# Expert stage rework: token-id scatter matrices, half-width down projection and scatter, group gather split over two pairs, pools resized

A Trainium2 kernel in Tile, reviewed for correctness before it was run.

## The reference

~~~python
import math
import jax, jax.numpy as jnp
from jax import lax
import numpy as np
D_MODEL = 1024
BATCH = 1
SEQ = 512
DEPTH = 1
POOL_WINDOWS = (2, 4, 8, 16)
N_POOL_GROUPS = len(POOL_WINDOWS)
POOL_WIDTH = D_MODEL // 2
POOL_GROUP = POOL_WIDTH // N_POOL_GROUPS
N_HEADS = 4
HEAD_DIM = D_MODEL // 16
V_HEAD_DIM = 2 * HEAD_DIM
QK_WIDTH = N_HEADS * 2 * HEAD_DIM
ATTN_WIDTH = N_HEADS * V_HEAD_DIM
Q_BLOCK = 128
OFF_POOL = 0
OFF_Q = OFF_POOL + POOL_WIDTH
OFF_K = OFF_Q + QK_WIDTH
OFF_V = OFF_K + QK_WIDTH
OFF_GP = OFF_V + ATTN_WIDTH
OFF_GA = OFF_GP + D_MODEL
IN_WIDTH = OFF_GA + D_MODEL
N_GROUPS = 4
EXPERTS_PER_GROUP = 8
N_EXPERTS = N_GROUPS * EXPERTS_PER_GROUP
TOP_K = 2
D_EXPERT = D_MODEL // 2
ROW_BLOCK = 512
EPS = 1e-6
kernel_name = "hybrid_pool_diffattn_hmoe_block"
def rmsnorm(x, g):
    xf = x.astype(jnp.float32)
    y = xf * lax.rsqrt(jnp.mean(xf * xf, axis=-1, keepdims=True) + EPS)
    return (y * g.astype(jnp.float32)).astype(x.dtype)
def lambda_init(layer):
    return 0.8 - 0.6 * math.exp(-0.3 * layer)
def alibi_slopes():
    return jnp.asarray([2.0 ** (-8.0 * (h + 1) / N_HEADS) for h in range(N_HEADS)], jnp.float32)
def pool_mixer(u, w_grp, scale):
    B, S, C = u.shape
    uf = u.astype(jnp.float32)
    c0 = jnp.concatenate([jnp.zeros((B, 1, C), jnp.float32), jnp.cumsum(uf, axis=1)], axis=1)
    t = jnp.arange(S)
    outs = []
    for g, w in enumerate(POOL_WINDOWS):
        sl = slice(g * POOL_GROUP, (g + 1) * POOL_GROUP)
        cg = c0[:, :, sl]
        upper = cg[:, 1:]
        lower = jnp.pad(cg[:, :S + 1 - w], ((0, 0), (w - 1, 0), (0, 0)))
        cnt = jnp.minimum(t + 1, w).astype(jnp.float32)[None, :, None]
        outs.append((upper - lower) / cnt - uf[:, :, sl])
    d = jnp.stack(outs, axis=2).astype(u.dtype)
    y = jnp.einsum('bsgc,gcd->bsgd', d, w_grp).reshape(B, S, POOL_WIDTH)
    return y * scale
def diff_attention(q, k, v, q_g, k_g, lam, subln_g, lam_init):
    B, S = q.shape[0], q.shape[1]
    qf = rmsnorm(q.astype(jnp.float32), q_g) * (HEAD_DIM ** -0.5)
    kf = rmsnorm(k.astype(jnp.float32), k_g)
    slopes = alibi_slopes()
    nb = S // Q_BLOCK
    kpos = jnp.arange(S)
    qb = qf.reshape(B, nb, Q_BLOCK, N_HEADS, 2, HEAD_DIM).transpose(1, 0, 2, 3, 4, 5)
    def block(args):
        qblk, i = args
        qpos = i * Q_BLOCK + jnp.arange(Q_BLOCK)
        dist = (qpos[:, None] - kpos[None, :]).astype(jnp.float32)
        bias = jnp.where(dist[None] >= 0, -slopes[:, None, None] * dist[None], -jnp.inf)
        s = jnp.einsum('bqhmd,bkhmd->bhmqk', qblk, kf) + bias[None, :, None]
        p = jax.nn.softmax(s, axis=-1)
        a = p[:, :, 0] - lam * p[:, :, 1]
        return jnp.einsum('bhqk,bkhe->bqhe', a.astype(v.dtype), v)
    o = lax.map(block, (qb, jnp.arange(nb)))
    o = o.transpose(1, 0, 2, 3, 4).reshape(B, S, N_HEADS, V_HEAD_DIM)
    o = rmsnorm(o, subln_g) * (1.0 - lam_init)
    return o.reshape(B, S, ATTN_WIDTH)
def hier_moe(hn, w_rg, b_rg, w_re, b_re, w_gate, w_up, w_down):
    N, D = hn.shape
    pg = jax.nn.softmax((hn @ w_rg).astype(jnp.float32) + b_rg.astype(jnp.float32), axis=-1)
    p_top, g_idx = lax.top_k(pg, 1)
    le = ((hn @ w_re).astype(jnp.float32) + b_re.astype(jnp.float32)).reshape(N, N_GROUPS, EXPERTS_PER_GROUP)
    le_sel = jnp.take_along_axis(le, g_idx[:, :, None], axis=1)[:, 0]
    pe = jax.nn.softmax(le_sel, axis=-1)
    pv, e_idx = lax.top_k(pe, TOP_K)
    wts = p_top * pv / jnp.sum(pv, axis=-1, keepdims=True)
    eid = (g_idx * EXPERTS_PER_GROUP + e_idx).reshape(-1)
    tok = jnp.repeat(jnp.arange(N, dtype=jnp.int32), TOP_K)
    wflat = wts.reshape(-1)
    M = N * TOP_K
    order = jnp.argsort(eid)
    s_eid, s_tok, s_w = eid[order], tok[order], wflat[order]
    counts = jnp.bincount(eid, length=N_EXPERTS)
    padded = (counts + ROW_BLOCK - 1) // ROW_BLOCK * ROW_BLOCK
    pend = jnp.cumsum(padded)
    pstart = pend - padded
    start = jnp.cumsum(counts) - counts
    dest = pstart[s_eid] + jnp.arange(M) - start[s_eid]
    n_blocks = -(-M // ROW_BLOCK) + N_EXPERTS
    P = n_blocks * ROW_BLOCK
    slot_tok = jnp.zeros((P,), jnp.int32).at[dest].set(s_tok)
    slot_w = jnp.zeros((P,), jnp.float32).at[dest].set(s_w)
    block_eid = jnp.minimum(jnp.searchsorted(pend, jnp.arange(n_blocks) * ROW_BLOCK, side='right'), N_EXPERTS - 1)
    def expert_block(args):
        toks, wb, e = args
        xb = hn[toks]
        hdn = jax.nn.silu(xb @ w_gate[e]) * (xb @ w_up[e])
        return (hdn @ w_down[e]) * wb[:, None].astype(hn.dtype)
    yb = lax.map(expert_block, (slot_tok.reshape(n_blocks, ROW_BLOCK), slot_w.reshape(n_blocks, ROW_BLOCK), block_eid))
    return jnp.zeros((N, D), hn.dtype).at[slot_tok].add(yb.reshape(P, D))
def setup_inputs(seed: int = 0) -> dict:
    key = jax.random.key(seed)
    ks = jax.random.split(key, 24)
    f32 = jnp.float32
    nrm = lambda k, shape, fan: jax.random.normal(k, shape, f32) * (fan ** -0.5)
    gain = lambda k, shape: 1.0 + 0.02 * jax.random.normal(k, shape, f32)
    L = DEPTH
    return {
        "x": jax.random.normal(ks[0], (BATCH, SEQ, D_MODEL), f32),
        "norm1_g": gain(ks[1], (L, D_MODEL)),
        "w_in": nrm(ks[2], (L, D_MODEL, IN_WIDTH), D_MODEL),
        "pool_w": nrm(ks[3], (L, N_POOL_GROUPS, POOL_GROUP, POOL_GROUP), POOL_GROUP),
        "pool_scale": gain(ks[4], (L, POOL_WIDTH)),
        "w_pool_up": nrm(ks[5], (L, POOL_WIDTH, D_MODEL), POOL_WIDTH),
        "q_norm_g": gain(ks[6], (L, HEAD_DIM)),
        "k_norm_g": gain(ks[7], (L, HEAD_DIM)),
        "lambda_q1": 0.1 * jax.random.normal(ks[8], (L, HEAD_DIM), f32),
        "lambda_k1": 0.1 * jax.random.normal(ks[9], (L, HEAD_DIM), f32),
        "lambda_q2": 0.1 * jax.random.normal(ks[10], (L, HEAD_DIM), f32),
        "lambda_k2": 0.1 * jax.random.normal(ks[11], (L, HEAD_DIM), f32),
        "subln_g": gain(ks[12], (L, V_HEAD_DIM)),
        "w_attn_up": nrm(ks[13], (L, ATTN_WIDTH, D_MODEL), ATTN_WIDTH),
        "w_out": nrm(ks[14], (L, D_MODEL, D_MODEL), D_MODEL),
        "norm2_g": gain(ks[15], (L, D_MODEL)),
        "w_router_group": nrm(ks[16], (L, D_MODEL, N_GROUPS), D_MODEL),
        "b_router_group": 0.01 * jax.random.normal(ks[17], (L, N_GROUPS), f32),
        "w_router_expert": nrm(ks[18], (L, D_MODEL, N_EXPERTS), D_MODEL),
        "b_router_expert": 0.01 * jax.random.normal(ks[19], (L, N_EXPERTS), f32),
        "w_expert_gate": nrm(ks[20], (L, N_EXPERTS, D_MODEL, D_EXPERT), D_MODEL),
        "w_expert_up": nrm(ks[21], (L, N_EXPERTS, D_MODEL, D_EXPERT), D_MODEL),
        "w_expert_down": nrm(ks[22], (L, N_EXPERTS, D_EXPERT, D_MODEL), D_EXPERT),
    }
def reference(x, norm1_g, w_in, pool_w, pool_scale, w_pool_up, q_norm_g, k_norm_g, lambda_q1, lambda_k1,
              lambda_q2, lambda_k2, subln_g, w_attn_up, w_out, norm2_g, w_router_group, b_router_group,
              w_router_expert, b_router_expert, w_expert_gate, w_expert_up, w_expert_down):
    B, S, D = x.shape
    for l in range(DEPTH):
        lam_init = lambda_init(l)
        h = rmsnorm(x, norm1_g[l])
        proj = h @ w_in[l]
        u = proj[..., OFF_POOL:OFF_Q]
        q = proj[..., OFF_Q:OFF_K].reshape(B, S, N_HEADS, 2, HEAD_DIM)
        k = proj[..., OFF_K:OFF_V].reshape(B, S, N_HEADS, 2, HEAD_DIM)
        v = proj[..., OFF_V:OFF_GP].reshape(B, S, N_HEADS, V_HEAD_DIM)
        gate_p = jax.nn.sigmoid(proj[..., OFF_GP:OFF_GA])
        gate_a = jax.nn.sigmoid(proj[..., OFF_GA:IN_WIDTH])
        pool_out = pool_mixer(u, pool_w[l], pool_scale[l]) @ w_pool_up[l]
        lam = (jnp.exp(jnp.sum(lambda_q1[l].astype(jnp.float32) * lambda_k1[l].astype(jnp.float32)))
               - jnp.exp(jnp.sum(lambda_q2[l].astype(jnp.float32) * lambda_k2[l].astype(jnp.float32))) + lam_init)
        attn_out = diff_attention(q, k, v, q_norm_g[l], k_norm_g[l], lam, subln_g[l], lam_init) @ w_attn_up[l]
        x = x + (gate_p * pool_out + gate_a * attn_out) @ w_out[l]
        hn = rmsnorm(x, norm2_g[l]).reshape(B * S, D)
        x = x + hier_moe(hn, w_router_group[l], b_router_group[l], w_router_expert[l], b_router_expert[l],
                         w_expert_gate[l], w_expert_up[l], w_expert_down[l]).reshape(B, S, D)
    return x
_drawn_inputs = setup_inputs
def setup_inputs(seed=0):
    import zlib
    import numpy as np
    out = dict(_drawn_inputs(seed))
    spreads = {}
    factors = {'pool_scale': 11.037,
     'q_norm_g': 3.502,
     'k_norm_g': 5.683,
     'lambda_k1': 8.0,
     'lambda_q2': 8.0,
     'subln_g': 11.306,
     'b_router_group': 20.548,
     'b_router_expert': 16.386,
     'norm2_g': 4.089}
    for name, (base, spread) in spreads.items():
        noise = np.random.default_rng([zlib.crc32(name.encode()), seed]).standard_normal(out[name].shape)
        drawn = base * np.exp(spread * noise) if base else spread * noise
        out[name] = __import__('jax').numpy.asarray(drawn.astype(out[name].dtype))
    for name, factor in factors.items():
        out[name] = (out[name] * factor).astype(out[name].dtype)
    return out
~~~

## The kernel before

This version passed the check below.

Parts that the change does not touch are left out, as marked.

~~~python
import math
from contextlib import ExitStack
import concourse.bass as bass
import concourse.tile as tile
from concourse import mybir
from concourse.bass import ds
from concourse._compat import with_exitstack
F32 = mybir.dt.float32
F32R = mybir.dt.float32r
BF16 = mybir.dt.bfloat16
F16 = mybir.dt.float16
I32 = mybir.dt.int32
U32 = mybir.dt.uint32
AF = mybir.ActivationFunctionType
OP = mybir.AluOpType
AX = mybir.AxisListType
ET = mybir.EngineType
SEQ, D = 512, 1024
NT, ND = SEQ // 128, D // 128
H, HD = 4, 64
POOL_W = (2, 4, 8, 16)
OFF_POOL, OFF_Q, OFF_K, OFF_V, OFF_GP, OFF_GA = 0, 512, 1024, 1536, 2048, 3072
NG, EPG, NE = 4, 8, 32
DE = 512
CAP = 64
NOV = 16
EPS = 1e-6
LAM_INIT = 0.8 - 0.6 * math.exp(-0.3 * 0)
NEG = -1.0e30
HN_SCALE = 2.0 ** 10
W_SCALE = 2.0 ** 14
NBIG = 23
NSM = 6
WARM = 12
LEAD = 6
OUT_ORDER = ((0, 0), (1, 0), (0, 1), (2, 0), (1, 1), (3, 0), (2, 1), (3, 1))
STG = 2
PF = (6, 4, 3, 5)
P_OVER = 6
HOLD = 2
@with_exitstack
def hybrid_block_kernel(
    ctx: ExitStack,
    tc: tile.TileContext,
    x: bass.AP,
    norm1_g: bass.AP,
    w_in: bass.AP,
    pool_w: bass.AP,
    pool_scale: bass.AP,
    w_pool_up: bass.AP,
    q_norm_g: bass.AP,
    k_norm_g: bass.AP,
    lambda_q1: bass.AP,
    lambda_k1: bass.AP,
# ... lines 55 to 68 left out
):
# ... lines 70 to 74 left out
    const = ctx.enter_context(tc.tile_pool(name="const", bufs=1))
    tiny = ctx.enter_context(tc.tile_pool(name="tiny", bufs=3))
    big = ctx.enter_context(tc.tile_pool(name="big", bufs=NBIG))
    sm = ctx.enter_context(tc.tile_pool(name="sm", bufs=NSM))
    psum = ctx.enter_context(tc.tile_pool(name="psum", bufs=8, space=bass.MemoryType.PSUM))
    ctx.enter_context(tc.manual_schedule())
    names = iter(range(10 ** 6))
    def S(shape, dt=F32, name="s"):
        return big.tile(shape, dt, tag="S", name=f"{name}{next(names)}")
    def T(name="t"):
        return sm.tile([128, 512], F32, tag="T", name=f"{name}{next(names)}")
    def T_half(name):
        return sm.tile([128, 1024], F16, tag="T", name=f"{name}{next(names)}")
    def bank(name="b", shape=(128, 512)):
        return psum.tile(list(shape), F32, tag="B", name=f"{name}{next(names)}")
    def small(shape, tag, dt=F32, bufs=3):
        return tiny.tile(shape, dt, tag=tag, name=f"{tag}{next(names)}", bufs=bufs)
    mm = nc.tensor.matmul
    tt = nc.vector.tensor_tensor
    ts = nc.vector.tensor_scalar
    stt = nc.vector.scalar_tensor_tensor
    def f(ap):
        return ap.bitcast(F32)
    xt = [S([128, 2, D], name="x") for _ in range(2)]
    def x_tile(t):
        return xt[t // 2][:, t % 2, :]
    def load_x(t):
        nc.sync.dma_start(x_tile(t), x_rows[t * 128:(t + 1) * 128, :])
    def bcast(ap, n):
        return bass.AP(tensor=ap.tensor, offset=ap.offset, ap=[[0, 128], [1, n]])
    pieces = []
    for c0 in (OFF_Q, OFF_K, OFF_V, OFF_POOL, OFF_GP, OFF_GP + 512, OFF_GA):
        pieces += [(w_in, 0, c0), (w_in, 4, c0)]
    pieces += [(w_pool_up, 0, 0), (w_pool_up, 0, 512), (w_attn_up, 0, 0)]
    pieces += [(w_in, 0, OFF_GA + 512), (w_in, 4, OFF_GA + 512), (w_attn_up, 0, 512)]
    N_GEMM = len(pieces)
# ... lines 111 to 113 left out
    def stage_to(n):
        while n_loaded[0] < min(n, len(pieces)):
            i = n_loaded[0]
            w, k0, c0 = pieces[i]
            st = S([128, 4, 512], name="w")
            nc.sync.dma_start(st, w[k0 * 128:(k0 + 4) * 128, c0:c0 + 512].rearrange("(k p) c -> p k c", p=128))
            staged[i] = st
            n_loaded[0] += 1
    def split_to(n):
        while n_split[0] < min(n, 4 * len(pieces)):
            i, c = divmod(n_split[0], 4)
            if c == 0:
                stage_to(i + 1)
                ready[i] = (S([128, 4, 512], F32R, name="wh"), S([128, 4, 512], F32R, name="wl"))
            src, hi, lo = staged[i][:, c, :], ready[i][0][:, c, :], ready[i][1][:, c, :]
            if pieces[i][0] is w_in:
                g = g1c[:, pieces[i][1] + c:pieces[i][1] + c + 1]
                nc.scalar.mul(hi, src, g)
                stt(lo, src, g, f(hi), op0=OP.mult, op1=OP.subtract)
            else:
                nc.scalar.copy(hi, src)
                tt(lo, src, f(hi), op=OP.subtract)
            if c == 3:
                del staged[i]
                stage_to(i + STG)
            n_split[0] += 1
    g1c = const.tile([128, ND], F32, name="g1c")
    load_x(0)
    load_x(1)
    nc.sync.dma_start(g1c, bass.AP(tensor=norm1_g.tensor, offset=norm1_g.offset, ap=[[1, 128], [128, ND]]))
    stage_to(1)
    for t in range(2, NT):
        load_x(t)
    stage_to(2)
    jp = const.tile([128, 128], F32, name="jp")
    nc.gpsimd.iota(jp, pattern=[[1, 128]], base=0, channel_multiplier=-1, allow_small_or_imprecise_dtypes=True)
    ident = const.tile([128, 128], F32, name="ident")
    ts(ident, jp, 0.0, None, op0=OP.is_equal)
    ident_h = const.tile([128, 128], F16, name="ident_h")
    mhalf = const.tile([128, 8], F32, name="mhalf")
    nc.gpsimd.memset(mhalf, -0.5)
    def rsqrt(r, ms):
        nc.gpsimd.tensor_tensor(r, ms, mhalf[:, :ms.shape[-1]], op=OP.pow)
    qk_g = const.tile([128, 2], F32, name="qk_g")
    lam_v = T("lam_v")[:, :4 * HD].rearrange("p (i d) -> p i d", i=4)
    cols = const.tile([128, 8], F32, name="cols")
    wgrp = T("wgrp")[:, :512].rearrange("p (g d) -> p g d", g=4)
    wr = const.tile([128, ND, NG + NE], F32, name="wr")
    br = const.tile([128, NG + NE], F32, name="br")
    for i, g in enumerate((q_norm_g, k_norm_g)):
        for m in range(2):
            nc.sync.dma_start(qk_g[m * 64:(m + 1) * 64, i:i + 1],
                              bass.AP(tensor=g.tensor, offset=g.offset, ap=[[1, 64], [1, 1]]))
    stage_to(4)
    for i, v in enumerate((lambda_q1, lambda_k1, lambda_q2, lambda_k2)):
        nc.sync.dma_start(lam_v[:, i, :], bcast(v, HD))
    nc.sync.dma_start(cols[:, 0:4], bass.AP(tensor=pool_scale.tensor, offset=pool_scale.offset,
# ... lines 171 to 175 left out
    g2c = const.tile([128, ND], F32, name="g2c")
    g2p = const.tile([128, ND], F32, name="g2p")
    nc.sync.dma_start(g2p, bass.AP(tensor=norm2_g.tensor, offset=norm2_g.offset, ap=[[ND, 128], [1, ND]]))
    nc.sync.dma_start(g2c, bass.AP(tensor=norm2_g.tensor, offset=norm2_g.offset, ap=[[1, 128], [128, ND]]))
    nc.sync.dma_start(br[:, :NG], bcast(b_rg, NG))
    nc.sync.dma_start(br[:, NG:], bcast(b_re, NE))
    bias4 = S([128, H, SEQ], name="bias")
    rc = const.tile([128, 16], F32, name="rc")
    neglam = const.tile([128, 1], F32, name="neglam")
    dist = T("dist")[:, :SEQ]
    nc.gpsimd.iota(dist, pattern=[[-1, SEQ]], base=SEQ - 128, channel_multiplier=1,
                   allow_small_or_imprecise_dtypes=True)
# ... lines 188 to 190 left out
    def late_consts():
# ... lines 192 to 200 left out
        lsum = const.tile([128, 2], F32, name="lsum")
# ... lines 202 to 208 left out
    rst = const.tile([128, NT], F32, name="rst")
# ... lines 210 to 247 left out
    def qk_norm(b):
# ... lines 249 to 259 left out
        return qs
    def qk_transpose(qs, which, t):
        p = bank("tq", (128, 4, 128))
        for h in range(H):
# ... lines 264 to 364 left out
    def pool_group(g, b):
        w = POOL_W[g]
        PAD = 16
# ... lines 368 to 400 left out
    def after(n, fn):
        tasks.append((unit_no[0] + n, fn))
    bq = [bank("q") for _ in range(NT)]
    warm = bank("warm", (128, 4, 128))
    for j in range(WARM):
        mm(warm[:, j % 4, :], ident, ident, start=True, stop=True)
    xn = [h_norm(0), h_norm(1)]
    h_transpose(0, xn[0])
# ... lines 409 to 413 left out
    for t in range(NT):
        tok_unit(bq[t], 0, 0, t, hT, True, False)
        unit_no[0] += 1
        if t + 2 < NT:
            h_transpose(t + 2, xn[t + 2])
        else:
            split_to(4 + 2 * (t - 1))
    late_consts()
    split_to(8)
    def qk_done(b, which, t):
        qs = qk_norm(b)
        after(4, lambda: qk_transpose(qs, which, t))
    for t in range(NT):
        tok_unit(bq[t], 1, 1, t, hT, False, True)
        qk_done(bq[t], 0, t)
        tick()
    bk = [bank("k") for _ in range(NT)]
    for kh in range(2):
        for t in range(NT):
# ... lines 433 to 441 left out
    after(5, att_step)
    vv = S([128, NT, SEQ], name="v")
    bv = [bank("v") for _ in range(NT)]
    for kh in range(2):
        for t in range(NT):
# ... lines 447 to 450 left out
    def ch_group(i0, src2, evac):
        bs = [bank("g") for _ in range(4)]
        for kh in range(len(src2)):
            i = i0 + kh
# ... lines 455 to 459 left out
    def evac_u(g, b):
        gen = pool_group(g, b)
        next(gen)
        after(2, lambda: next(gen))
        after(4, lambda: next(gen))
    ch_group(6, hT, evac_u)
    gate_raw = {}
    def evac_gate(n):
        gate_raw[n] = S([128, 4, SEQ], name="gate")
        def go(blk, b):
            nc.scalar.copy(gate_raw[n][:, blk, :], b)
        return go
    ch_group(8, hT, evac_gate(0))
    ch_group(10, hT, evac_gate(1))
# ... lines 474 to 478 left out
    def evac_pool(n):
        def go(blk, b):
            tt(gate_raw[n][:, blk, :], b, gate_raw[n][:, blk, :], op=OP.mult)
        return go
    def evac_attn(n):
        def go(blk, b):
            if blk == 0:
                merged[n] = (S([128, 4, SEQ], F32R, name="mh"), S([128, 4, SEQ], F32R, name="ml"))
            m = T("m")[:, :SEQ]
            tt(m, b, gate_raw[2 + n][:, blk, :], op=OP.mult)
            tt(m, m, gate_raw[n][:, blk, :], op=OP.add)
            hi, lo = merged[n]
            nc.scalar.copy(hi[:, blk, :], m)
            tt(lo[:, blk, :], m, f(hi[:, blk, :]), op=OP.subtract)
        return go
    sigmoid(0)
    ch_group(14, [yT], evac_pool(0))
# ... lines 496 to 500 left out
    ch_group(16, [oT], evac_attn(0))
    gate_raw[3] = S([128, 4, SEQ], name="gate")
    def evac_ga1(blk, b):
        nc.scalar.activation(gate_raw[3][:, blk, :], b, AF.Sigmoid)
    ch_group(17, hT, evac_ga1)
    stage_to(len(pieces))
    acc = [S([128, 2, D], name="acc") for _ in range(2)]
    def acc_t(t):
        return acc[t // 2][:, t % 2, :]
    for t in range(2):
        nc.sync.dma_start(acc[t], x_rows[t * 256:(t + 1) * 256, :].rearrange("(t p) d -> p t d", p=128))
# ... lines 512 to 514 left out
    for e in range(0, NE, 2):
        for w in "guq" if e == NE - 2 else "gud":
            for part in range(4 if w == "q" else 2):
                for par in range(2):
                    order.append((w, e + par, part))
    e_next = [0]
    def expert_ap(w, e, half):
        e = ds(e, 1) if isinstance(e, int) else e
        if w == "q":
            return w_down[e].rearrange("e (p j) n -> p (e j) n", j=4)[:, :, 256 * half:256 * (half + 1)]
        if w == "d":
            return w_down[e].rearrange("e (p j) n -> p (e j) n", j=4)[:, 2 * half:2 * half + 2, :]
        src = w_gate if w == "g" else w_up
        return src[e].rearrange("e (p j) n -> p (e j) n", j=8)[:, 4 * half:4 * half + 4, :]
    def prefetch(n):
        for _ in range(n):
            if e_next[0] < len(order):
                key = order[e_next[0]]
                e_next[0] += 1
                st = S({"d": [128, 2, 1024], "q": [128, 4, 256]}.get(key[0], [128, 4, 512]), name="e")
                nc.sync.dma_start(st, expert_ap(*key))
                ew[key] = st
    hn = []
    iota_g = const.tile([128, NG], F32, name="iota_g")
    nc.gpsimd.iota(iota_g, pattern=[[-1, NG]], base=NG, channel_multiplier=0, allow_small_or_imprecise_dtypes=True)
    iota_u = const.tile([128, NE], F32, name="iota_u")
    nc.gpsimd.iota(iota_u, pattern=[[1, NE]], base=0, channel_multiplier=0, allow_small_or_imprecise_dtypes=True)
    slot1 = const.tile([128, CAP], F32, name="slot1")
    nc.gpsimd.iota(slot1, pattern=[[1, CAP]], base=1, channel_multiplier=0, allow_small_or_imprecise_dtypes=True)
    ones_b = const.tile([128, 128], BF16, name="ones_b")
    nc.gpsimd.memset(ones_b, 1.0)
    tri = const.tile([128, 128], BF16, name="tri")
    ts(tri, jp, 0.0, None, op0=OP.is_gt)
    A_b = const.tile([128, NT, NE], BF16, name="A_b")
    R1 = const.tile([128, NT, NE], F32, name="R1")
    Wst = const.tile([128, NT, NE, 2], F16, name="Wst")
    sel = {}
    first = {}
    def x2_half(t, hf, b):
        a = acc_t(t)[:, hf * 512:(hf + 1) * 512]
        tt(a, b, a, op=OP.add)
        if hf == 0:
            sel[t] = {"ss": small([128, 2], "ss2", bufs=4)}
        nc.scalar.activation(T("sq2")[:, :512], a, AF.Square, accum_out=sel[t]["ss"][:, hf:hf + 1])
    def x2_rstd(t):
        ss = sel[t]["ss"]
        ms = small([128, 1], "ms")
        tt(ms, ss[:, 0:1], ss[:, 1:2], op=OP.add)
        ts(ms, ms, HN_SCALE ** -2 / D, HN_SCALE ** -2 * EPS, op0=OP.mult, op1=OP.add)
        sel[t]["r"] = small([128, 1], "r2", bufs=4)
        rsqrt(sel[t]["r"], ms)
    def hn_split(t):
        hn_hi(t)
        hn_lo(t, 0, ND)
    def hn_parts(t):
        return (z[:, t] for z in hn)
    def x2_cols(t):
        return acc_t(t).rearrange("p (q j) -> p j q", j=ND)
    def hn_hi(t):
        if t == 0:
            hn.extend(S([128, NT, ND, 128], F16, name="hn") for _ in range(2))
        hi, _ = hn_parts(t)
        nc.scalar.mul(hi, x2_cols(t), sel[t]["r"])
    def hn_lo(t, j0, j1):
        hi, lo = hn_parts(t)
        stt(lo[:, j0:j1], x2_cols(t)[:, j0:j1], sel[t]["r"], hi[:, j0:j1], op0=OP.mult, op1=OP.subtract)
    def rt_transpose(t, hf):
        sel[t]["T", hf] = T("xgT")[:, :512].rearrange("p (j q) -> p j q", j=4)
        p = bank("th", (128, 4, 128))
        for j in range(4):
            c = hf * 4 + j
            nc.tensor.transpose(p[:, j, :], acc_t(t)[:, c * 128:(c + 1) * 128], ident)
        nc.scalar.copy(sel[t]["T", hf], p)
    def rt_logits(t, *halves):
        if t in (0, NT - 1) and 0 in halves:
            first["lg", t] = bank("lg", (128, NT, 128))
        q = sel[t]
        q["lg"] = first["lg", NT - 1 if t == NT - 1 else 0][:, t]
        for hf in halves:
            for j in range(4 * hf, 4 * hf + 4):
                mm(q["lg"][:, :NG + NE], q["T", hf][:, j % 4, :], wr[:, j, :], start=j == 0, stop=j == ND - 1)
    def select_ops(t):
        q = sel[t]
        lg = small([128, NG + NE], "lg", bufs=4)
        stt(lg, q["lg"][:, :NG + NE], q["r"], br, op0=OP.mult, op1=OP.add)
        yield
        mg = small([128, 1], "mg", bufs=4)
        nc.vector.tensor_reduce(mg, lg[:, :NG], axis=AX.X, op=OP.max)
        yield
        cand = small([128, NG], "cand")
        best = small([128, 1], "best")
        stt(cand, lg[:, :NG], mg, iota_g, op0=OP.is_equal, op1=OP.mult)
        yield
        nc.vector.tensor_reduce(best, cand, axis=AX.X, op=OP.max)
        yield
        pen = small([128, NG], "pen")
        ts(pen, iota_g, best, NEG, op0=OP.not_equal, op1=OP.mult)
        yield
        le = small([128, NG, EPG], "le", bufs=4)
        tt(le, lg[:, NG:].rearrange("p (g e) -> p g e", e=EPG), pen[:, :, None].to_broadcast([128, NG, EPG]),
           op=OP.add)
        yield
        le = le.rearrange("p g e -> p (g e)")
        top = small([128, 8], "top", bufs=4)
        nc.vector.max(top, le)
        yield
        idx = small([128, 8], "idx", U32)
        nc.vector.max_index(idx, top, le)
        yield
        idf = small([128, 2], "idf", bufs=4)
        nc.vector.tensor_copy(idf, idx[:, 0:2])
        yield
        o1 = small([128, NE], "o1", bufs=4)
        ts(o1, iota_u, idf[:, 0:1], None, op0=OP.is_equal)
        yield
        stt(A_b[:, t, :], iota_u, idf[:, 1:2], o1, op0=OP.is_equal, op1=OP.add)
        yield
        q["v"] = (lg, le, mg, top, idf, o1)
# ... lines 633 to 640 left out
    def rt_rank(t):
        rk = sel[t]["lg"][:, 64:64 + NE]
        for s in range(t):
            mm(rk, ones_b, A_b[:, s, :], start=s == 0, stop=False)
        mm(rk, tri, A_b[:, t, :], start=t == 0, stop=True)
        stt(R1[:, t, :], rk, 1.0, A_b[:, t, :], op0=OP.add, op1=OP.mult)
    def rt_weights(t):
        lg, le, mg, top, idf, o1 = sel[t]["v"]
        nm = small([128, 2], "nm")
        ts(nm[:, 0:1], mg, -1.0, None, op0=OP.mult)
        ts(nm[:, 1:2], top[:, 0:1], -1.0, None, op0=OP.mult)
        ex = small([128, NG + NE], "ex")
        sums = small([128, 2], "sums")
# ... lines 654 to 660 left out
        ps = small([128, 1], "ps")
        ts(pp, pv, rs[:, 1:2], None, op0=OP.mult)
        tt(ps, pp[:, 0:1], pp[:, 1:2], op=OP.add)
        rp = small([128, 1], "rp")
        nc.vector.reciprocal(rp, ps)
        ts(pp, pp, rs[:, 0:1], rp, op0=OP.mult, op1=OP.mult)
        wt = small([128, NE], "wt")
        ts(wt, o1, pp[:, 0:1], W_SCALE, op0=OP.mult, op1=OP.mult)
        o2 = small([128, NE], "o2")
        ts(o2, iota_u, idf[:, 1:2], pp[:, 1:2], op0=OP.is_equal, op1=OP.mult)
        stt(wt, o2, W_SCALE, wt, op0=OP.mult, op1=OP.add)
        nc.vector.tensor_copy(Wst[:, t, :, 0], wt)
        tt(Wst[:, t, :, 1], wt, Wst[:, t, :, 0], op=OP.subtract)
    def ranked(t):
        rt_rank(t)
        prep_P(0, t, t + 1, first)
    def gather_first(t, ks=(0, 1)):
        gather(P_of(first), 4 * CAP, t, t + 1, first, ks)
    def out_proj():
        i = N_GEMM
        bs = [bank("wo") for _ in range(NT)]
        prefetch(PF[0])
        for kq in range(2):
            for t in range(NT):
                tok_unit(bs[t], i + kq, kq, t, merged, kq == 0, kq == 1)
                if kq == 1:
                    x2_half(t, 0, bs[t])
                    after(2, lambda t=t: rt_transpose(t, 0))
                tick()
        prefetch(PF[1])
        last = NT - 1
        bs = {}
        mid = None
        for n, (t, kq) in enumerate(OUT_ORDER):
            if kq == 0:
                bs[t] = bank("wo")
            tok_unit(bs[t], i + 2 + kq, kq, t, merged, kq == 0, kq == 1, mid)
            mid = None
            if kq == 1:
                x2_half(t, 1, bs[t])
                x2_rstd(t)
                if t < last:
                    mid = lambda t=t: rt_transpose(t, 1)
                    after(1, lambda t=t: hn_split(t))
                    after(2, lambda t=t: rt_logits(t, 0, 1))
                    after(2, lambda t=t: rt_select(t))
                if t < last - 1:
                    after(3, lambda t=t: ranked(t))
            if n == 6:
                rt_logits(last, 0)
# ... lines 711 to 715 left out
        gather_first(0, (1,))
        rt_logits(last, 1)
        hn_hi(last)
        ranked(last - 1)
        gather_first(1)
        gather_first(last - 1, (0,))
        rt_select(last)
        rt_rank(last)
        gather_first(last - 1, (1,))
        prep_P(0, last, last + 1, first)
        hn_lo(last, 0, 4)
        hn_lo(last, 4, 8)
        prefetch(PF[3])
        gather_first(last)
        groups[0] = first
        for t in range(NT):
            rt_weights(t)
    def make_P(P, col, sl):
        ne, n_slot = P.shape[1:]
        tt(P, sl[:, None, :].to_broadcast([128, ne, n_slot]), col[:, :, None].to_broadcast([128, ne, n_slot]),
           op=OP.is_equal)
    def gather(P, n, t0, t1, st, ks=(0, 1)):
        per = 512 // n
        if t0 == 0 and 0 in ks:
            st["b"] = [bank("xg", (128, per, n)) for _ in range(ND // per)]
            st["x"] = S([128, ND, n], name="xT") if ND * n > 512 else \
                T("xT")[:, :ND * n].rearrange("p (j s) -> p j s", j=ND)
        for k in ks:
            for i, b in enumerate(st["b"]):
                for t in range(t0, t1):
                    for j in range(per):
                        mm(b[:, j, :], hn[k][:, t, i * per + j, :], P(t),
                           start=t + k + j == 0, stop=t == NT - 1 and k == 1 and j == per - 1)
                if t1 == NT and k == 1:
                    jj = slice(i * per, (i + 1) * per)
                    tt(st["x"][:, jj, :], b, g2p[:, jj, None].to_broadcast([128, per, n]), op=OP.mult)
        return st["x"]
    def scatter_mats(Pp, np_, w):
        b = bank("tp", (128, 4, 128))
        for t in range(NT):
            mm(b[:np_, t, :], Pp(t), ident_h, start=True, stop=True)
        PT = T("PT")[:, :SEQ].bitcast(F32R)
        nc.vector.tensor_copy(PT[:np_], b[:np_].rearrange("p a b -> p (a b)"))
        bw = bank("ws")
        ne = w.shape[2]
        for t in range(NT):
            mm(bw[:np_, :2 * ne], Pp(t), w[:, t].rearrange("p e k -> p (e k)"), start=t == 0, stop=t == NT - 1)
        ws = small([128, 4], "ws")
        nc.vector.tensor_copy(ws[:np_, :2 * ne], bw[:np_, :2 * ne])
        wv = small([128, 1], "wv")
        for par in range(ne):
            s = slice(par * CAP, (par + 1) * CAP)
            ts(wv[s], ws[s, 2 * par:2 * par + 1], ws[s, 2 * par + 1:2 * par + 2], 1.0 / W_SCALE, op0=OP.add, op1=OP.mult)
        return PT, wv
    def ffn_in(b, xs, w, half):
        for k in range(4):
            j = half * 4 + k
            for par in range(len(xs)):
                s = slice(par * CAP, (par + 1) * CAP)
                mm(b[s, :], xs[par][:, j, :], w[par][:, k, :], start=j == 0, stop=j == 7)
    def ffn_h(bg_, bu, np_):
        sg = T("sg")[:, :512]
        nc.scalar.activation(sg[:np_], bg_[:np_], AF.Silu)
        h = T("h")[:, :512].rearrange("p (j q) -> p j q", j=4)
        tt(h[:np_], bu[:np_].rearrange("p (q j) -> p j q", j=4), sg[:np_].rearrange("p (q j) -> p j q", j=4),
           op=OP.mult)
        return h
    def ffn_hT(h, np_):
        b = bank("ht", (128, 4, 128))
        for j in range(4):
            nc.tensor.transpose(b[:, j, :np_], h[:np_, j, :], ident[:np_, :np_])
        hTt = T("hT")[:, :512].rearrange("p (j q) -> p j q", j=4)
        nc.vector.tensor_copy(hTt[:, :, :np_], b[:, :, :np_])
        return hTt
    def quarter_down(hTt, wv, w, q, np_, yhl=None, by=None):
        split = len(w) == 2 and isinstance(w[0], list)
        n = len(w[0]) if split else len(w)
        y = (bank("y") if by is None else by)[:, :256]
        for j in range(4):
            for par in range(n):
                s = slice(par * CAP, (par + 1) * CAP)
                r = w[j // 2][par][:, j % 2, q * 256:(q + 1) * 256] if split else w[par][:, j, :]
                mm(y[s, :], hTt[:, j, s], r, start=j == 0, stop=j == 3)
        if yhl is None:
            yhl = T("yq")[:, :512].bitcast(F32R).rearrange("p (k c) -> p k c", k=2)
        nc.scalar.mul(yhl[:np_, 0], y[:np_], wv[:np_])
        stt(yhl[:np_, 1], y[:np_], wv[:np_], f(yhl[:np_, 0]), op0=OP.mult, op1=OP.subtract)
        return yhl
    def quarter_scatter(PT, q, yhl, np_, store, bs=None):
        cs = slice(q * 256, (q + 1) * 256)
        for tp in range(NT // 2):
            b = (bank("sc") if bs is None else bs).rearrange("p (i c) -> p i c", i=2)
            for i in range(2):
                t = 2 * tp + i
                for k in range(2):
                    mm(b[:, i, :], PT[:np_, t * 128:(t + 1) * 128], yhl[:np_, k, :], start=k == 0, stop=k == 1)
            a = acc[tp][:, :, cs]
            tt(a, b, a, op=OP.add)
            if store:
                nc.sync.dma_start(out_rows[tp * 256:(tp + 1) * 256, cs].rearrange("(t p) c -> p t c", p=128), a)
    def take(w, e, part):
        return [ew.pop((w, e + par, part)) for par in range(2)]
    groups = {}
    def prep_P(g, t0, t1, st):
        if t0 == 0:
            st["P"] = T_half("P")[:, :NT * 4 * CAP].rearrange("p (t e s) -> p t e s", t=NT, e=4)
        for t in range(t0, t1):
            make_P(st["P"][:, t], R1[:, t, 4 * g:4 * g + 4], slot1)
    def P_of(st):
        return lambda t: st["P"][:, t].rearrange("p e s -> p (e s)")
    out_proj()
    prev = None
    ov_i = const.tile([128, NOV + 1], I32, name="ov_i")
    offs = const.tile([128, NOV], F32, name="offs")
    def list_overflow():
        cnt = bank("cnt")
        for t in range(NT):
            mm(cnt[:, :NE], ones_b, A_b[:, t, :], start=t == 0, stop=t == NT - 1)
        nb = const.tile([128, NE], F32, name="nb")
        ts(nb, cnt[:, :NE], float(CAP), None, op0=OP.is_gt)
        for b in range(2, SEQ // CAP):
            stt(nb, cnt[:, :NE], float(b * CAP), nb, op0=OP.is_gt, op1=OP.add)
        end = const.tile([128, 2, NE], F32, name="end")
        nc.vector.tensor_copy(end[:, 0, :], nb)
        k, cur = 1, 0
        while k < NE:
            nc.vector.tensor_copy(end[:, 1 - cur, :k], end[:, cur, :k])
            tt(end[:, 1 - cur, k:], end[:, cur, k:], end[:, cur, :NE - k], op=OP.add)
            cur, k = 1 - cur, 2 * k
        iota_o = const.tile([128, NOV], F32, name="iota_o")
        nc.gpsimd.iota(iota_o, pattern=[[1, NOV]], base=0, channel_multiplier=0, allow_small_or_imprecise_dtypes=True)
        before = T("before")[:, :NOV * NE].rearrange("p (i e) -> p i e", i=NOV)
        tt(before, end[:, cur, None, :].to_broadcast([128, NOV, NE]), iota_o[:, :, None].to_broadcast([128, NOV, NE]),
           op=OP.is_le)
        ov = const.tile([128, NOV + 1], F32, name="ov")
        nc.vector.tensor_reduce(ov[:, :NOV], before, axis=AX.X, op=OP.add)
        ts(ov[:, :NOV], ov[:, :NOV], float(NE - 1), None, op0=OP.min)
        nc.vector.tensor_copy(ov[:, NOV:], end[:, cur, NE - 1:])
        nc.vector.tensor_copy(ov_i, ov)
        tt(before, before, nb[:, None, :].to_broadcast([128, NOV, NE]), op=OP.mult)
        nc.vector.tensor_reduce(offs, before, axis=AX.X, op=OP.add)
        tt(offs, iota_o, offs, op=OP.subtract)
        ts(offs, offs, 1.0, float(CAP), op0=OP.add, op1=OP.mult)
    def run_overflow():
        n_over = nc.values_load(ov_i[0:1, NOV:NOV + 1], min_val=0, max_val=NOV - 1)
        w = S([128, 4, 512], name="ow")
        scr = S([128, 4, 512], name="oscr")
        xT = scr[:, 0].rearrange("p (j s) -> p j s", j=ND)
        sg, hTt = scr[:, 1], scr[:, 3].rearrange("p (j q) -> p j q", j=4)
        h = scr[:, 2].rearrange("p (j q) -> p j q", j=4)
        P = T_half("oP")[:, :NT * CAP].rearrange("p (t s) -> p t s", t=NT)
        PT = T("oPT")[:, :SEQ].bitcast(F32R)
        yq = T("oy")[:, :512].bitcast(F32R).rearrange("p (k c) -> p k c", k=2)
        banks = [bank("ob") for _ in range(7)]
        rcol = small([128, NT], "rcol", bufs=1)
        wcol = small([128, NT, 2], "wcol", F16, bufs=1)
        wv = small([128, 4], "owv", bufs=1)
        with tc.For_i(0, n_over, 1) as i:
            e = nc.values_load(ov_i[0:1, ds(i, 1)], min_val=0, max_val=NE - 1)
            ts(rcol, R1[:, :, ds(e, 1)].rearrange("p t o -> p (t o)"), offs[:, ds(i, 1)], None, op0=OP.subtract)
            nc.vector.tensor_copy(wcol, Wst[:, :, ds(e, 1), :].rearrange("p t o k -> p t (o k)"))
            bx, bt, bw = banks[0].rearrange("p (j s) -> p j s", j=ND), banks[1], banks[2]
            for t in range(NT):
                make_P(P[:, t:t + 1], rcol[:, t:t + 1], slot1)
                for j in range(ND):
                    for k in range(2):
                        mm(bx[:, j, :], hn[k][:, t, j, :], P[:, t, :], start=t == 0 and j + k == 0,
                           stop=t == NT - 1 and j + k == ND)
                mm(bw[:CAP, :2], P[:, t, :], wcol[:, t, :], start=t == 0, stop=t == NT - 1)
                mm(bt[:CAP, t * 128:(t + 1) * 128], P[:, t, :], ident_h, start=True, stop=True)
            tt(xT, bx, g2p[:, :, None].to_broadcast([128, ND, CAP]), op=OP.mult)
            nc.vector.tensor_copy(PT[:CAP], bt[:CAP])
            nc.vector.tensor_copy(wv[:CAP, 0:2], bw[:CAP, :2])
            ts(wv[:CAP, 2:3], wv[:CAP, 0:1], wv[:CAP, 1:2], 1.0 / W_SCALE, op0=OP.add, op1=OP.mult)
            for k, b in (("g", banks[3]), ("u", banks[4])):
                for half in range(2):
                    nc.sync.dma_start(w, expert_ap(k, ds(e, 1), half))
                    ffn_in(b, [xT], [w], half)
            nc.scalar.activation(sg[:CAP], banks[3][:CAP], AF.Silu)
            tt(h[:CAP], banks[4][:CAP].rearrange("p (q j) -> p j q", j=4),
               sg[:CAP].rearrange("p (q j) -> p j q", j=4), op=OP.mult)
            bh = banks[1].rearrange("p (j q) -> p j q", j=4)
            for j in range(4):
                nc.tensor.transpose(bh[:, j, :CAP], h[:CAP, j, :], ident[:CAP, :CAP])
            nc.vector.tensor_copy(hTt[:, :, :CAP], bh[:, :, :CAP])
            for q in range(4):
                wq = w.rearrange("p a b -> p (a b)")[:, :1024].rearrange("p (j c) -> p j c", j=4)
                nc.sync.dma_start(wq, expert_ap("q", ds(e, 1), q))
                quarter_down(hTt, wv[:, 2:3], [wq], q, CAP, yq, banks[5])
                quarter_scatter(PT, q, yq, CAP, False, banks[6])
    for p in range(NE // 2):
        e = 2 * p
        g = p // 2
        st = groups[g]
        c0 = (p % 2) * 2 * CAP
        xs = [st["x"][:, :, c0 + par * CAP:c0 + (par + 1) * CAP] for par in range(2)]
        bg_ = bank("gate")
        for half in range(2):
            ffn_in(bg_, xs, take("g", e, half), half)
        prefetch(4)
        following = {}
        if p % 2 == 1 and g + 1 < NE // 4:
            prep_P(g + 1, 0, NT, following)
        bu = bank("up")
        for half in range(2):
            ffn_in(bu, xs, take("u", e, half), half)
        prefetch(4 - HOLD * (p == P_OVER))
        h = ffn_h(bg_, bu, 128)
        PT, wv = scatter_mats(lambda t: P_of(st)(t)[:, c0:c0 + 2 * CAP], 128, Wst[:, :, e:e + 2, :])
        if following:
            gather(P_of(following), 4 * CAP, 0, NT, following)
            groups[g + 1] = following
        hTt = ffn_hT(h, 128)
        if prev:
            quarter_scatter(*prev)
        last_pair = p == NE // 2 - 1
        halves = None if last_pair else [take("d", e, half) for half in range(2)]
        yq = {}
        for q in range(4):
            w = take("q", e, q) if last_pair else halves
            yq[q] = quarter_down(hTt, wv, w, q, 128)
            if q > 0:
                quarter_scatter(PT, q - 1, yq[q - 1], 128, last_pair)
        prev = (PT, 3, yq[3], 128, last_pair)
        if p == P_OVER:
            run_overflow()
        prefetch(4 + HOLD * (p == P_OVER))
        if p == 1:
            list_overflow()
    quarter_scatter(*prev)
_INS = ['x', 'norm1_g', 'w_in', 'pool_w', 'pool_scale', 'w_pool_up', 'q_norm_g', 'k_norm_g', 'lambda_q1', 'lambda_k1',
        'lambda_q2', 'lambda_k2', 'subln_g', 'w_attn_up', 'w_out', 'norm2_g', 'w_router_group', 'b_router_group',
        'w_router_expert', 'b_router_expert', 'w_expert_gate', 'w_expert_up', 'w_expert_down']
_OUTS = [((1, 512, 1024), 'float32')]
def kernel(**inputs):
    import numpy as _np
    import concourse.bacc as _bacc
    from concourse.bass_utils import run_bass_kernel_spmd as _run
    nc = _bacc.Bacc("TRN2", target_bir_lowering=False, num_devices=1)
    arrays, args = {}, []
    for name in _INS:
        a = _np.ascontiguousarray(inputs[name])
        arrays[f"in_{name}_dram"] = a
        args.append(nc.dram_tensor(f"in_{name}_dram", a.shape, mybir.dt.from_np(a.dtype), kind="ExternalInput").ap())
    for i, (shape, dtype) in enumerate(_OUTS):
        args.append(nc.dram_tensor(f"out_{i}_dram", shape, mybir.dt.float32, kind="ExternalOutput").ap())
    with tile.TileContext(nc) as tc:
        hybrid_block_kernel(tc, *args)
    r = _run(nc, [arrays], core_ids=[0])
    return r.results[0]["out_0_dram"]
~~~

## The change

The change cheapens the expert loop. The slot-to-token scatter matrix is no longer transposed through TensorE. A third column of `Wst` carries the token number, a small matmul returns it per slot, and one VectorE compare against `tok_row` builds `PT`. Down projection and scatter work on 512-column halves. The next group's gather is spread over both pairs of the current group, with the pools rebalanced to 22 large and 8 small slots.

~~~diff
--- before.py
+++ after.py
@@ -28,10 +28,10 @@
 LAM_INIT = 0.8 - 0.6 * math.exp(-0.3 * 0)
 NEG = -1.0e30
 HN_SCALE = 2.0 ** 10
 W_SCALE = 2.0 ** 14
-NBIG = 23
-NSM = 6
+NBIG = 22
+NSM = 8
 WARM = 12
 LEAD = 6
 OUT_ORDER = ((0, 0), (1, 0), (0, 1), (2, 0), (1, 1), (3, 0), (2, 1), (3, 1))
 STG = 2
@@ -546,9 +546,14 @@
     tri = const.tile([128, 128], BF16, name="tri")
     ts(tri, jp, 0.0, None, op0=OP.is_gt)
     A_b = const.tile([128, NT, NE], BF16, name="A_b")
     R1 = const.tile([128, NT, NE], F32, name="R1")
-    Wst = const.tile([128, NT, NE, 2], F16, name="Wst")
+    Wst = const.tile([128, NT, NE, 3], F16, name="Wst")
+    tok_id = const.tile([128, NT], F32, name="tok_id")
+    nc.gpsimd.iota(tok_id, pattern=[[128, NT]], base=1, channel_multiplier=1, allow_small_or_imprecise_dtypes=True)
+    nc.gpsimd.tensor_copy(Wst[:, :, :, 2], tok_id[:, :, None].to_broadcast([128, NT, NE]))
+    tok_row = const.tile([128, SEQ], F32, name="tok_row")
+    nc.gpsimd.iota(tok_row, pattern=[[1, SEQ]], base=1, channel_multiplier=0, allow_small_or_imprecise_dtypes=True)
     sel = {}
     first = {}
     def x2_half(t, hf, b):
         a = acc_t(t)[:, hf * 512:(hf + 1) * 512]
@@ -733,41 +738,42 @@
     def make_P(P, col, sl):
         ne, n_slot = P.shape[1:]
         tt(P, sl[:, None, :].to_broadcast([128, ne, n_slot]), col[:, :, None].to_broadcast([128, ne, n_slot]),
            op=OP.is_equal)
-    def gather(P, n, t0, t1, st, ks=(0, 1)):
+    def gather(P, n, t0, t1, st, ks=(0, 1), part=None):
         per = 512 // n
+        if t0 == 0 and 0 in ks and part in (None, 0):
+            st["x"] = S([128, ND, n], name="xT")
+        which = range(ND // per) if part is None else range(2 * part, 2 * part + 2)
         if t0 == 0 and 0 in ks:
-            st["b"] = [bank("xg", (128, per, n)) for _ in range(ND // per)]
-            st["x"] = S([128, ND, n], name="xT") if ND * n > 512 else \
-                T("xT")[:, :ND * n].rearrange("p (j s) -> p j s", j=ND)
+            st.setdefault("b", {}).update({i: bank("xg", (128, per, n)) for i in which})
         for k in ks:
-            for i, b in enumerate(st["b"]):
+            for i in which:
+                b = st["b"][i]
                 for t in range(t0, t1):
                     for j in range(per):
                         mm(b[:, j, :], hn[k][:, t, i * per + j, :], P(t),
                            start=t + k + j == 0, stop=t == NT - 1 and k == 1 and j == per - 1)
                 if t1 == NT and k == 1:
                     jj = slice(i * per, (i + 1) * per)
                     tt(st["x"][:, jj, :], b, g2p[:, jj, None].to_broadcast([128, per, n]), op=OP.mult)
         return st["x"]
-    def scatter_mats(Pp, np_, w):
-        b = bank("tp", (128, 4, 128))
+    def slot_info(P, e):
+        bw = bank("ws")
         for t in range(NT):
-            mm(b[:np_, t, :], Pp(t), ident_h, start=True, stop=True)
+            mm(bw[:, :6], P(t), Wst[:, t, e:e + 2, :].rearrange("p e k -> p (e k)"), start=t == 0, stop=t == NT - 1)
+        ws = small([128, 6], "ws", bufs=4)
+        nc.vector.tensor_copy(ws, bw[:, :6])
+        wv = small([128, 1], "wv", bufs=4)
+        for par in range(2):
+            r = slice(par * CAP, (par + 1) * CAP)
+            ts(wv[r], ws[r, 3 * par:3 * par + 1], ws[r, 3 * par + 1:3 * par + 2], 1.0 / W_SCALE, op0=OP.add,
+               op1=OP.mult)
+        return ws, wv
+    def scatter_mat(ws):
         PT = T("PT")[:, :SEQ].bitcast(F32R)
-        nc.vector.tensor_copy(PT[:np_], b[:np_].rearrange("p a b -> p (a b)"))
-        bw = bank("ws")
-        ne = w.shape[2]
-        for t in range(NT):
-            mm(bw[:np_, :2 * ne], Pp(t), w[:, t].rearrange("p e k -> p (e k)"), start=t == 0, stop=t == NT - 1)
-        ws = small([128, 4], "ws")
-        nc.vector.tensor_copy(ws[:np_, :2 * ne], bw[:np_, :2 * ne])
-        wv = small([128, 1], "wv")
-        for par in range(ne):
-            s = slice(par * CAP, (par + 1) * CAP)
-            ts(wv[s], ws[s, 2 * par:2 * par + 1], ws[s, 2 * par + 1:2 * par + 2], 1.0 / W_SCALE, op0=OP.add, op1=OP.mult)
-        return PT, wv
+        ts(PT, tok_row, ws[:, 2:3], None, op0=OP.is_equal)
+        return PT
     def ffn_in(b, xs, w, half):
         for k in range(4):
             j = half * 4 + k
             for par in range(len(xs)):
@@ -812,8 +818,25 @@
             a = acc[tp][:, :, cs]
             tt(a, b, a, op=OP.add)
             if store:
                 nc.sync.dma_start(out_rows[tp * 256:(tp + 1) * 256, cs].rearrange("(t p) c -> p t c", p=128), a)
+    def half_down(hTt, wv, w, hf):
+        y = bank("y")
+        for j in range(4):
+            for par in range(2):
+                r = slice(par * CAP, (par + 1) * CAP)
+                mm(y[r, :], hTt[:, j, r], w[j // 2][par][:, j % 2, hf * 512:(hf + 1) * 512], start=j == 0, stop=j == 3)
+        hi, lo = (T(n)[:, :512].bitcast(F32R) for n in ("yh", "yl"))
+        nc.scalar.mul(hi, y, wv)
+        stt(lo, y, wv, f(hi), op0=OP.mult, op1=OP.subtract)
+        return hi, lo
+    def half_scatter(PT, hf, y2):
+        for t in range(NT):
+            b = bank("sc")
+            for k in range(2):
+                mm(b, PT[:, t * 128:(t + 1) * 128], y2[k], start=k == 0, stop=k == 1)
+            a = acc_t(t)[:, hf * 512:(hf + 1) * 512]
+            tt(a, b, a, op=OP.add)
     def take(w, e, part):
         return [ew.pop((w, e + par, part)) for par in range(2)]
     groups = {}
     def prep_P(g, t0, t1, st):
@@ -872,9 +895,9 @@
         wv = small([128, 4], "owv", bufs=1)
         with tc.For_i(0, n_over, 1) as i:
             e = nc.values_load(ov_i[0:1, ds(i, 1)], min_val=0, max_val=NE - 1)
             ts(rcol, R1[:, :, ds(e, 1)].rearrange("p t o -> p (t o)"), offs[:, ds(i, 1)], None, op0=OP.subtract)
-            nc.vector.tensor_copy(wcol, Wst[:, :, ds(e, 1), :].rearrange("p t o k -> p t (o k)"))
+            nc.vector.tensor_copy(wcol, Wst[:, :, ds(e, 1), 0:2].rearrange("p t o k -> p t (o k)"))
             bx, bt, bw = banks[0].rearrange("p (j s) -> p j s", j=ND), banks[1], banks[2]
             for t in range(NT):
                 make_P(P[:, t:t + 1], rcol[:, t:t + 1], slot1)
                 for j in range(ND):
@@ -902,48 +925,63 @@
                 wq = w.rearrange("p a b -> p (a b)")[:, :1024].rearrange("p (j c) -> p j c", j=4)
                 nc.sync.dma_start(wq, expert_ap("q", ds(e, 1), q))
                 quarter_down(hTt, wv[:, 2:3], [wq], q, CAP, yq, banks[5])
                 quarter_scatter(PT, q, yq, CAP, False, banks[6])
+    info = {}
+    def infos(g):
+        for par in range(2):
+            c = par * 2 * CAP
+            st = groups[g]
+            info[2 * g + par] = slot_info(lambda t: P_of(st)(t)[:, c:c + 2 * CAP], 4 * g + 2 * par)
     for p in range(NE // 2):
         e = 2 * p
         g = p // 2
         st = groups[g]
         c0 = (p % 2) * 2 * CAP
+        last_pair = p == NE // 2 - 1
         xs = [st["x"][:, :, c0 + par * CAP:c0 + (par + 1) * CAP] for par in range(2)]
+        more = g + 1 < NE // 4
+        if p % 2 == 0 and more:
+            groups[g + 1] = {}
+            prep_P(g + 1, 0, NT, groups[g + 1])
         bg_ = bank("gate")
         for half in range(2):
             ffn_in(bg_, xs, take("g", e, half), half)
         prefetch(4)
-        following = {}
-        if p % 2 == 1 and g + 1 < NE // 4:
-            prep_P(g + 1, 0, NT, following)
         bu = bank("up")
         for half in range(2):
             ffn_in(bu, xs, take("u", e, half), half)
         prefetch(4 - HOLD * (p == P_OVER))
         h = ffn_h(bg_, bu, 128)
-        PT, wv = scatter_mats(lambda t: P_of(st)(t)[:, c0:c0 + 2 * CAP], 128, Wst[:, :, e:e + 2, :])
-        if following:
-            gather(P_of(following), 4 * CAP, 0, NT, following)
-            groups[g + 1] = following
+        if prev:
+            half_scatter(*prev)
+        if p == 0:
+            infos(0)
+        PT = scatter_mat(info[p][0])
+        wv = info[p][1]
         hTt = ffn_hT(h, 128)
-        if prev:
-            quarter_scatter(*prev)
-        last_pair = p == NE // 2 - 1
-        halves = None if last_pair else [take("d", e, half) for half in range(2)]
-        yq = {}
-        for q in range(4):
-            w = take("q", e, q) if last_pair else halves
-            yq[q] = quarter_down(hTt, wv, w, q, 128)
-            if q > 0:
-                quarter_scatter(PT, q - 1, yq[q - 1], 128, last_pair)
-        prev = (PT, 3, yq[3], 128, last_pair)
+        if more:
+            gather(P_of(groups[g + 1]), 4 * CAP, 0, NT, groups[g + 1], part=p % 2)
+            if p % 2 == 1:
+                infos(g + 1)
+        if last_pair:
+            yq = {}
+            for q in range(4):
+                yq[q] = quarter_down(hTt, wv, take("q", e, q), q, 128)
+                if q > 0:
+                    quarter_scatter(PT, q - 1, yq[q - 1], 128, True)
+            quarter_scatter(PT, 3, yq[3], 128, True)
+            break
+        halves = [take("d", e, half) for half in range(2)]
+        y0 = half_down(hTt, wv, halves, 0)
+        y1 = half_down(hTt, wv, halves, 1)
+        half_scatter(PT, 0, y0)
+        prev = (PT, 1, y1)
         if p == P_OVER:
             run_overflow()
         prefetch(4 + HOLD * (p == P_OVER))
         if p == 1:
             list_overflow()
-    quarter_scatter(*prev)
 _INS = ['x', 'norm1_g', 'w_in', 'pool_w', 'pool_scale', 'w_pool_up', 'q_norm_g', 'k_norm_g', 'lambda_q1', 'lambda_k1',
         'lambda_q2', 'lambda_k2', 'subln_g', 'w_attn_up', 'w_out', 'norm2_g', 'w_router_group', 'b_router_group',
         'w_router_expert', 'b_router_expert', 'w_expert_gate', 'w_expert_up', 'w_expert_down']
 _OUTS = [((1, 512, 1024), 'float32')]
~~~

## The check

The check is the build for the chip, then a run in the instruction-level simulator with its race detector on. The run must end, and the outputs must be finite and agree with the reference within bounds. The ways it can end:

A. it passes
B. a data race: two accesses to the same memory (SBUF, PSUM or DRAM) that nothing orders, a PSUM bank conflict among them
C. a semaphore race: a wait that different increments can meet, or an increment or clear that is not ordered with a wait and can change what the wait sees
D. deadlock or hang: instructions wait on each other for ever, whether the build finds the cycle, the simulator stops, or the run times out
E. NaN or inf turns up in an output or on the way
F. wrong values: finite, but they differ from the reference by more than the check allows
G. a read of memory that was never written or still holds another tile's data, or an access out of bounds
H. the build refuses the kernel: no space, an operand or instruction that the hardware rules do not allow, or a check of the builder such as low-precision accumulation
I. the chip stops the program with an error

## The review, before the run

**Slots of tag "S", the main risk.** Every S slot is 8 KiB, and the change lowers `NBIG` from 23 to 22. `PF = (6, 4, 3, 5)` and the `prefetch(4)` calls are unchanged.

Count the live S tiles at the end of `out_proj`:
- `acc` holds 2, live until the last scatter.
- `hn` holds 2, live until the last group's gather.
- The expert prefetches hold 6 + 4 + 3 + 5 = 18: all 12 tiles of pair 0 and 6 of pair 1. The use of `PF[2]` falls in omitted lines 711 to 715; the other three are visible.
- The first group's `xT` holds 1.

That is 23, exactly the old pool. The new pool has 22.

The order settles who loses. `st["x"] = S([128, ND, n], name="xT")` is called early, but a slot is taken at the first write. That write is `tt(st["x"][:, jj, :], b, ...)`, which runs only under `t1 == NT and k == 1`. For the first group this happens in `gather_first(last)`, after `prefetch(PF[3])`. So all 18 expert tiles precede it, and 2 + 2 + 18 fills all 22 slots.

Nothing can free one. The g and u tiles are released by `ffn_in`, which reads `xs`, a slice of this same `xT`. The d tiles wait on `hTt`, which comes from those results. The pair 1 tiles come later still. `hn` is read by later gathers, and `acc` lives to the end. The older weight and `merged` tiles do not help, because the 22 counted tiles already exclude them. `xT` waits for an expert tile, and every expert tile waits for `xT`.

**Steady state.** The new `part=p % 2` gather first writes the next `xT` in the even pair, while the current one is still needed by the odd pair. Total demand is 2 + 2 + 2 + 18 = 24 against 22. The old code wrote it after the last `ffn_in` on the old `xT`, so that slot could be reused. The new code might still progress, since `ffn_hT` precedes the gather and `half_down` can release four d tiles. The first group has no such escape.

**Slots of tag "T".** The peak in an even pair is P, PT, hT, yh0, yl0, yh1 and yl1, which is 7 of 8. At overflow, P, PT, yh1 and yl1 plus three overflow tiles are also 7. Safe.

**PSUM.** Each gather part opens two `xg` banks and evacuates them in the same call. `gate`, `up`, `ws`, `ht`, `y` and `sc` are drained in turn, and overflow takes 7 of 8. Safe.

**SBUF space.** Large and small pools go from 184 + 12 to 176 + 16 KiB. `tok_row` adds 2 KiB and `Wst` 256 bytes. The total shrinks.

**Token ids.** Values 1 to 512 are exact in F16, and each slot holds at most one token. An empty slot gives 0, and `tok_row` starts at 1, so no column matches. Column 2 serves both experts because the id does not depend on the expert.

**Weights.** `slot_info` uses stride 3 consistently, and overflow slices `0:2`. Four `ws` and `wv` buffers cover the three live at once.

**Accumulation.** The two halves of `y` start at partitions 0 and 64, so they lie in different quadrants. The Trainium skill's PSUM page limits a start flag's clearing to the written quadrants. Safe.

**Ordering.** There are no hand-written semaphores, and Tile orders the tile accesses. `half_scatter(*prev)` precedes the last pair's stores, and each later store follows its own add.

The place that deserves the least trust is the 22-slot pool against 18 prefetched tiles at the first `xT` write. The build's slot allocation should find this cycle. The remaining doubt is the unseen `PF[2]` call.

A 10%, B 2%, C 1%, D 79%, E 1%, F 3%, G 1%, H 3%, I 0%

Forecast: D.

## The result

The version deadlocked.

~~~text
DeadlockException: Deadlock detected!
Tile xT507_2759 (needed by I-2878, InstTensorTensor from kernel.py::758) is waiting for a slot of tag 'S' of pool 'big' (bufs=22); all of that tag's slots are held by acc399_2197, acc400_2198, e417_2307, e418_2309, e419_2311, e420_2313, e421_2315, e422_2317, e441_2476, e442_2478, e443_2480, e444_2482, e504_2753, e505_2755, e506_2757, e524_2858, e525_2860, e526_2862, e527_2864, e528_2866, hn452_2537, hn453_2538.
If the tiles on a line above must be live at the same time, raise bufs= for their tag or give some of them another tag.
  line 1000, in kernel: with tile.TileContext(nc) as tc:
~~~

## The repair

A later version passed the same check. Against the failing version:

~~~diff
--- before.py
+++ after.py
@@ -29,19 +29,19 @@
 NEG = -1.0e30
 HN_SCALE = 2.0 ** 10
 W_SCALE = 2.0 ** 14
 NBIG = 22
 NSM = 8
 WARM = 12
 LEAD = 6
 OUT_ORDER = ((0, 0), (1, 0), (0, 1), (2, 0), (1, 1), (3, 0), (2, 1), (3, 1))
 STG = 2
-PF = (6, 4, 3, 5)
+PF = (6, 4, 3, 4)
 P_OVER = 6
 HOLD = 2
 @with_exitstack
 def hybrid_block_kernel(
     ctx: ExitStack,
     tc: tile.TileContext,
     x: bass.AP,
     norm1_g: bass.AP,
     w_in: bass.AP,
@@ -823,20 +823,20 @@
         y = bank("y")
         for j in range(4):
             for par in range(2):
                 r = slice(par * CAP, (par + 1) * CAP)
                 mm(y[r, :], hTt[:, j, r], w[j // 2][par][:, j % 2, hf * 512:(hf + 1) * 512], start=j == 0, stop=j == 3)
         hi, lo = (T(n)[:, :512].bitcast(F32R) for n in ("yh", "yl"))
         nc.scalar.mul(hi, y, wv)
         stt(lo, y, wv, f(hi), op0=OP.mult, op1=OP.subtract)
         return hi, lo
-    def half_scatter(PT, hf, y2):
-        for t in range(NT):
+    def half_scatter(PT, hf, y2, t0=0, t1=NT):
+        for t in range(t0, t1):
             b = bank("sc")
             for k in range(2):
                 mm(b, PT[:, t * 128:(t + 1) * 128], y2[k], start=k == 0, stop=k == 1)
             a = acc_t(t)[:, hf * 512:(hf + 1) * 512]
             tt(a, b, a, op=OP.add)
     def take(w, e, part):
         return [ew.pop((w, e + par, part)) for par in range(2)]
     groups = {}
     def prep_P(g, t0, t1, st):
@@ -934,41 +934,42 @@
             info[2 * g + par] = slot_info(lambda t: P_of(st)(t)[:, c:c + 2 * CAP], 4 * g + 2 * par)
     for p in range(NE // 2):
         e = 2 * p
         g = p // 2
         st = groups[g]
         c0 = (p % 2) * 2 * CAP
         last_pair = p == NE // 2 - 1
         xs = [st["x"][:, :, c0 + par * CAP:c0 + (par + 1) * CAP] for par in range(2)]
         more = g + 1 < NE // 4
-        if p % 2 == 0 and more:
+        if p % 2 == 1 and more:
             groups[g + 1] = {}
             prep_P(g + 1, 0, NT, groups[g + 1])
         bg_ = bank("gate")
         for half in range(2):
             ffn_in(bg_, xs, take("g", e, half), half)
         prefetch(4)
         bu = bank("up")
         for half in range(2):
             ffn_in(bu, xs, take("u", e, half), half)
         prefetch(4 - HOLD * (p == P_OVER))
         h = ffn_h(bg_, bu, 128)
         if prev:
-            half_scatter(*prev)
+            half_scatter(*prev, 0, 3)
         if p == 0:
             infos(0)
+        hTt = ffn_hT(h, 128)
+        if prev:
+            half_scatter(*prev, 3, 4)
         PT = scatter_mat(info[p][0])
         wv = info[p][1]
-        hTt = ffn_hT(h, 128)
-        if more:
-            gather(P_of(groups[g + 1]), 4 * CAP, 0, NT, groups[g + 1], part=p % 2)
-            if p % 2 == 1:
-                infos(g + 1)
+        if p % 2 == 1 and more:
+            gather(P_of(groups[g + 1]), 4 * CAP, 0, NT, groups[g + 1])
+            infos(g + 1)
         if last_pair:
             yq = {}
             for q in range(4):
                 yq[q] = quarter_down(hTt, wv, take("q", e, q), q, 128)
                 if q > 0:
                     quarter_scatter(PT, q - 1, yq[q - 1], 128, True)
             quarter_scatter(PT, 3, yq[3], 128, True)
             break
         halves = [take("d", e, half) for half in range(2)]
~~~

## Which parts matter

Each of these was run through the same check:

- only the part of the repair at lines 38 to 38 (from `PF = (6, 4, 3, 5)`) of the failing version: passed the check
- only the part of the repair at lines 832 to 833 (from `def half_scatter(PT, hf, y2):`) of the failing version: deadlocked, as before

## Why

The fault is a slot count. `NBIG = 22` took one 8 KiB slot from tag "S" of pool `big`. `PF = (6, 4, 3, 5)` kept the number of expert tiles that `out_proj` prefetches. Those numbers add up to 18.

The message shows that the first group's gather is stuck. The expert tiles in its list fall into four runs: e417 to e422, e441 to e444, e504 to e506 and e524 to e528. That is 6 + 4 + 3 + 5, the four entries of `PF`. The waiter xT507 is named between e506 and e524. No other xT is among the holders, as there would be if a later group were waiting.

In code order the holders come first. `acc` and `hn` are written earlier in `out_proj` or before it. The last five expert tiles are written by `prefetch(PF[3])`. The waiter comes after that.

`st["x"] = S([128, ND, n], name="xT")` runs early, but the tile takes its slot at its first write. That write is `tt(st["x"][:, jj, :], b, ...)`, guarded by `if t1 == NT and k == 1:`. For the first group it is reached in `gather_first(last)`, after `prefetch(PF[3])`. By then 2 acc + 2 hn + 18 expert tiles hold all 22 slots.

None of these can be released before xT is written:
- `ffn_in` reads the g and u tiles together with `xs`, a slice of xT.
- `half_down` reads the d tiles together with `hTt`, which comes from the result of `ffn_in`.
- The six tiles of the second pair are read later still.
- The gathers of later groups read `hn`.
- `acc` is updated until the final scatter.

So xT waits for the release of one of these tiles, and each release waits directly or indirectly for xT. The old version needed the same 23 slots and had 23.

The repair line that removes the fault is `PF = (6, 4, 3, 4)`. The count becomes 2 + 2 + 17 + 1 = 22, and xT gets the last slot. Its run alone passed. This is a cure: the demand before pair 0 now fits the pool. It leaves no spare slot.

The split of `half_scatter` into `t0, t1` has nothing to do with it. That part alone deadlocked as before.

The remaining edits move `prep_P` and the whole gather back to the odd pair and reorder `ffn_hT`, `scatter_mat` and the scatters. No run of them alone is shown. They sit in the pair loop, which follows `out_proj()`, so they cannot free a slot for the wait reported here.

The run with only the `PF` line also shows that the gather split by `part=p % 2` is not a deadlock with 17 prefetched tiles. In an even pair such as pair 0 the count is 2 + 2 + 2 + 17 = 23 against 22. By the code, `hTt` is written before the gather, so both `half_down` matmul sets can finish and release four d tiles.

Going back to `NBIG = 23` would meet the first count too. It was not run with the new loop, and whether the SBUF space allows it is not shown.

## On a chip

The build stopped, so no program for the chip came out and nothing was run there. The code and the tool message show waits that no instruction can ever satisfy, and the Trainium skill's "Debugging Trainium Hangs" names an unsatisfiable set of dependencies as a cause of kernel hangs. If the same waits were emitted, the chip would be expected to hang too.

## The review in hindsight

The review named the fault and the letter. The deciding step was to separate the tile call from the first write: "a slot is taken at the first write". It then placed that write in `gather_first(last)`, after `prefetch(PF[3])`. Its sum of 2 + 2 + 18 filling 22 slots is the holder list of the message, tile for tile.

It also tested each kind of holder for a way out, so a tight count became a proven cycle. It marked `PF[2]` as the unseen call. The message shows that batch as e504 to e506, created before xT507, and confirms the assumption.

Its second worry, the even-pair demand "24 against 22", was left open with "might still progress". The run with only the `PF` line passed. With 17 tiles the demand there is still one above the pool, and the way out that the review named, the four d tiles released by `half_down`, explains why that is no cycle. No flaw in the review affected the forecast.

## What to carry to other kernels

When a change lowers a pool's `bufs`, recount every tile of that tag live at the fullest point, and lower any prefetch depth that was tuned to the old number. Place each tile in that count by its first write, since a tile requested early can be the last to ask for a slot. Demand above the pool need not be fatal, so follow each holder to its last reader and check whether that reader can run while the waiter still waits.
